# A change to a kernel

A Trainium2 kernel in raw Bass. Each change is traced through the code before it is run; then its result is given, and at the end why.

## The inputs

From the reference program:

~~~python
D_MODEL = 1024
BATCH = 1
SEQ = 256
DEPTH = 1
RWKV_HEADS = 8
RWKV_HEAD_DIM = 64
RWKV_WIDTH = RWKV_HEADS * RWKV_HEAD_DIM
DECAY_LORA = 64
ICLR_LORA = 64
GN_EPS = 64e-5
ATT_HEADS = 8
ATT_HEAD_DIM = 64
ATT_WIDTH = ATT_HEADS * ATT_HEAD_DIM
KV_LATENT = 128
IDX_HEADS = 8
IDX_HEAD_DIM = 64
TOPK_MAX = 256
Q_BLOCK = 128
NUM_BUCKETS = 32
MAX_DISTANCE = 128
NORM_EPS = 1e-6
COL_SIZES = (RWKV_WIDTH, RWKV_WIDTH, RWKV_WIDTH, DECAY_LORA, ICLR_LORA, RWKV_WIDTH,
             ATT_WIDTH, KV_LATENT, ATT_WIDTH, IDX_HEADS * IDX_HEAD_DIM, IDX_HEAD_DIM, IDX_HEADS,
             D_MODEL, D_MODEL)
N_SHIFT = 3 * RWKV_WIDTH + DECAY_LORA + ICLR_LORA
N_IN = sum(COL_SIZES)
CHUNK = 64
HG_HEADS = 8
HG_DK = 128
HG_DV = D_MODEL // HG_HEADS
HG_KW = HG_HEADS * HG_DK
HG_VW = HG_HEADS * HG_DV
FOX_HEADS = 8
FOX_DH = 128
FOX_W = FOX_HEADS * FOX_DH
MEM_LEN = 256
MEM_HEADS = 4
MEM_DH = D_MODEL // MEM_HEADS
D_FF = 2816
N_BRANCH = 2
EPS = 1e-6
IN_COLS = sum(IN_SPLITS)
def setup_inputs(seed=0):
    out = dict(first_inputs(seed))
    for name, value in second_inputs(seed + 1).items():
        if name != "x":
            out[name + "_2"] = value
    return out
def setup_inputs(seed=0):
    import zlib
    import numpy as np
    out = dict(_drawn_inputs(seed))
    spreads = {}
    factors = {'ada_b': 3.415,
     'norm_g': 3.047,
     'w2': 6.171,
     'k_k': 37.719,
     'k_a': 4.816,
     'lnx_g': 21.274,
     'lnx_b': 46.533,
     'kv_norm_g': 8.0,
     'rel_bias': 4.063,
     'b_gate_2': 8.0,
     'ffn2_pre_g_2': 3.097,
     'ffn2_post_g_2': 4.234}
    for name, (base, spread) in spreads.items():
        noise = np.random.default_rng([zlib.crc32(name.encode()), seed]).standard_normal(out[name].shape)
        drawn = base * np.exp(spread * noise) if base else spread * noise
        out[name] = __import__('jax').numpy.asarray(drawn.astype(out[name].dtype))
    for name, factor in factors.items():
        out[name] = (out[name] * factor).astype(out[name].dtype)
    return out
~~~

## The kernel

This version passes the check below. Parts that the changes do not touch are left out, as marked.

~~~python
import math
from contextlib import ExitStack
import numpy as np
import concourse.bass as bass
from concourse import mybir
F32 = mybir.dt.float32
F32R = mybir.dt.float32r
U32 = mybir.dt.uint32
ALU = mybir.AluOpType
# ... lines 10 to 16 stand in the diff
for _n, _w in [("c", 8), ("norm_g", 8), ("ada_b", 24), ("shift_mu", 13), ("w0", 4), ("a0", 4), ("k_k", 4),
               ("k_a", 4), ("r_k", 4), ("lnx_g", 4), ("lnx_b", 4), ("ffn1_pre_g_2", 8), ("mix_pre_g_2", 8),
               ("hg_lb_logits_2", 16), ("hg_norm_g_2", 8), ("b_gate_2", 16), ("mem_pre_g_2", 8),
               ("mem_kv_g_2", 8), ("ffn2_pre_g_2", 8), ("fox_f_bias_2", 1)]:
    VEC[_n] = (sum(w for _, w in VEC.values()), _w)
NVEC = sum(w for _, w in VEC.values())
# ... lines 23 to 52 left out
class Engine:
    def __init__(self, sem, serial):
        self.sem, self.serial, self.n, self.ops, self.seen = sem, serial, 0, [], {}
    def __call__(self, fn, *waits, inc=True):
        if self.serial and self.n:
            waits += (self.last(),)
        self.wait(*waits)
        if inc:
            self.n += 1
        self.ops.append((fn, self.sem if inc else None))
        return (self.sem, self.n)
    def wait(self, *waits):
        for w in waits:
            for sem, v in (w if isinstance(w, list) else [w]):
                if v > self.seen.get(sem.name, 0):
                    self.seen[sem.name] = v
                    self.ops.append((None, (sem, v)))
    def last(self):
        return (self.sem, self.n)
    def play(self, eng):
        for fn, s in self.ops:
# ... lines 74 to 77 left out
            elif isinstance(s, tuple):
                fn(eng).then_inc(*s)
            else:
                fn(eng).then_inc(s, 1)
class Loader:
    def __init__(self):
        self.q, self.count = Engine(None, False), {}
    def __call__(self, out, in_, sem, *waits):
        self.q.wait(*waits)
        self.q.ops.append((lambda e: e.dma_start(out, in_), (sem, 16)))
        self.count[sem.name] = self.count.get(sem.name, 0) + 16
        return (sem, self.count[sem.name])
def program(nc, I, consts, vecs, out):
    ctx = ExitStack()
    with ctx:
# ... lines 93 to 101 left out
        glob = Scope()
        V, A, G, T = (Engine(sem(n), s) for n, s in
# ... lines 104 to 108 left out
        s_raw = [sem(f"s_raw{i}") for i in range(NRAW)]
        s_misc = sem("s_misc")
# ... lines 111 to 119 stand in the diff
        st = glob("st", [P, 16])
        PS = [ctx.enter_context(nc.psum_tensor(f"ps{i}", [P, 512], F32)) for i in range(8)]
        free = [[] for _ in range(8)]
        turn = {"main": 0, "side": 0}
        BANKS = {"main": [0, 1, 2, 3], "side": [4, 5, 6, 7]}
        def bank(kind):
# ... lines 126 to 137 left out
        def enter():
            f = fence()
            for e in (V, A, G):
                e.wait(f)
            return f
        def tt(E, o, a, b, op, *w):
            return E(lambda e: e.tensor_tensor(o, a, b, op), *w)
        def ts(E, o, a, s1, s2, op0, op1, *w):
            if op1 is None:
                return E(lambda e: e.tensor_scalar(o, a, s1, None, op0), *w)
            return E(lambda e: e.tensor_scalar(o, a, s1, s2, op0, op1), *w)
        def stt(o, a, s, b, op0, op1, *w):
            return V(lambda e: e.scalar_tensor_tensor(out=o, in0=a, scalar=s, in1=b, op0=op0, op1=op1), *w)
        def act(o, a, f, *w, **kw):
            return A(lambda e: e.activation(o, a, f, **kw), *w)
        def cp(E, o, a, *w):
            if E is A:
                return act(o, a, ACT.Copy, *w)
            return E(lambda e: e.tensor_copy(o, a), *w)
        def mm(o, l, r, start, stop, *w, inc=False, skip=False):
            return T(lambda e: e.matmul(o, l, r, start=start, stop=stop, skip_group_check=skip), *w, inc=inc)
        def mm3(o, l, r, start, stop, *w, inc=False):
            mm(o, l[0], r[0], start, False, *w)
            mm(o, l[0], r[1], False, False)
            return mm(o, l[1], r[0], False, stop, inc=inc)
        def tr(o, a, *w, inc=False):
            return T(lambda e: e.transpose(o, a, ident), *w, inc=inc)
# ... lines 165 to 258 stand in the diff
            r = st[:, col:col + 2]
            a = act(r, r, ACT.Sqrt, scale=1.0 / n, bias=C("eps", eps, 1))
            return V(lambda e: e.reciprocal(r, r), a)
        class Ready:
            def __init__(self, hi, lo):
                self.p, self.tok = (hi, lo), [[] for _ in range(hi.shape[1])]
        h_ = Ready(*hT)
# ... lines 266 to 306 left out
        def run(gen):
            for _ in gen:
                pass
# ... lines 310 to 316 left out
        def post_evac(y, yg, t, n, p, m):
            c = slice(n * 512, n * 512 + 512)
            v = cp(V, y[:, t, c], p, m)
            tt(G, yg[:, t, c], y[:, t, c], row[:, c], ALU.mult, row_tok[0], v)
            return act(p, p, ACT.Square, v, accum_out=st[:, 8 + 2 * t + n:9 + 2 * t + n])
        def post(yg, t, half):
            a, g = A.last(), G.last()
            r = st[:, 12 + t:13 + t]
            v = tt(V, r, st[:, 8 + 2 * t:9 + 2 * t], st[:, 9 + 2 * t:10 + 2 * t], ALU.add, a)
# ... lines 326 to 328 left out
            row_free[0] = [g]
            return stt(x[:, t, :], yg[:, t, :], r, x[:, t, :], ALU.mult, ALU.add, g)
# ... lines 331 to 365 stand in the diff
            if pt is None:
# ... lines 367 to 369 left out
            for g in range(0, len(heads), 4):
                for t in range(2):
                    n = 128 * nkt[t]
                    for h0 in range(0, 4, 2):
                        b = bank("side")
                        T.wait(free[b])
# ... lines 376 to 419 left out
        for e in (V, A):
            e.wait(t_vec)
        first = {}
        def load_first():
            first["x"] = load(x[:, :, :], I["x"].rearrange("a (t p) d -> p (a t) d", p=P), s_const)
            first["con"] = load(con[:, :], consts, s_const)
            for e in (V, A, G, T):
                e.wait(first["con"])
        do(load_first)
        B1 = Scope()
        za = B1("za", [P, 4, 256])
        zb = B1("zb", [P, 4, 256])
        qq = B1("qq", [P, 8, 256])
# ... lines 433 to 437 left out
        gab = B1("gab", [P, 16, 256])
# ... lines 439 to 454 left out
        cs = B1("cs", [P, 8])
# ... lines 456 to 462 left out
        a = act(cs[:, :], vcol("c", 0, 8), ACT.Sigmoid)
        v = tt(V, cs[:, :], cs[:, :], vcol("c", 0, 8), ALU.mult, a)
        V(lambda e: e.memset(ones1[:, :], 1.0))
# ... lines 466 to 477 stand in the diff
                b = bank("main")
                o, w = PS[b][:, 0:2], free[b]
            for f in range(2):
                m = mm(o[:, f:f + 1], acc[:, z, f * 128:f * 128 + 128], ones1[:, :], True, True, v, w, inc=True)
            acc_free[z] = row_free[0] = [m]
            if j == 7:
                v = tt(V, mod[:, 0:16], PS[bmod][:, 0:16], vcol("ada_b", 0, 16), ALU.add, m)
                stt(hsc[:, :], mod[:, 8:16], 1.0, vcol("norm_g", 0, 8), ALU.add, ALU.mult)
# ... lines 486 to 493 stand in the diff
            if j in (3, 5):
                do(lambda: next(first["n"]))
        def first_norm():
            run(first["n"])
            load_small()
        do(first_norm)
        w_in = I["w_in"].rearrange("a r n -> (a r) n")
# ... lines 501 to 522 left out
        def shifted(t0):
            def evac(j0, p, m):
                n = p.shape[1]
                z = ((t0 + j0) // 2) % 2
                u, d = R["u"][:, z, 0:n, :], R["d"][:, z, 0:n, :]
                a = cp(A, u, p, m, V.last())
                tt(V, d[:, :, 1:256], u[:, :, 0:255], u[:, :, 1:256], ALU.subtract, a)
                v = ts(V, d[:, :, 0:1], u[:, :, 0:1], -1.0, None, ALU.mult, None)
                R["tok"] = V.last()
                for j in range(n):
                    f = t0 + j0 + j
                    v = stt(R["rkv"][:, f, :], d[:, j, :], vcol("shift_mu", f), u[:, j, :], ALU.mult, ALU.add)
# ... lines 535 to 544 stand in the diff
            sq = kt
            t = act(wa[0:64, :], wa[0:64, :], ACT.Tanh, V.last())
            for dst, p0, cb in ((lw, 0, "w0"), (a, 64, "a0")):
                for f in range(0, 4, 2):
                    b = bank("side")
# ... lines 550 to 776 left out
        def silu_fm(dst, t0):
            def evac(j0, p, m):
                a = act(dst[:, t0 + j0:t0 + j0 + 2, :], p, ACT.Sigmoid, m)
                return tt(V, dst[:, t0 + j0:t0 + j0 + 2, :], dst[:, t0 + j0:t0 + j0 + 2, :], p, ALU.mult, a)
            return evac
        def copy_fm(dst, t0):
            return lambda j0, p, m: cp(V, dst[:, t0 + j0:t0 + j0 + p.shape[1], :], p, m)
        def sig_fm(dst, t0, bias=None):
            def evac(j0, p, m):
                if bias is None:
                    return act(dst[:, t0 + j0:t0 + j0 + 2, :], p, ACT.Sigmoid, m)
                for j in range(2):
# ... lines 789 to 812 stand in the diff
            DS[0] = Scope()
# ... lines 814 to 894 left out
            yield from attention(S, "d", list(range(8)), logits, lambda t: wk[t][:, :],
                                 lambda h, kt_: lat[:, kt_, :], (1, 2), outp,
                                 qq[:, :, :].rearrange("p (j k) t -> p j k t", k=2))
        g_rw = rwkv()
        g_ds = dsa()
# ... lines 900 to 920 stand in the diff
            SC[0].close()
            v = tt(V, R["bonus"][:, :, :], R["bonus"][:, :, :], za[:, :, :], ALU.mult, R["yT"])
            v = cp(V, za[:, :, :], R["bonus"][:, :, :])
# ... lines 924 to 928 left out
            YA["b"] = Ready(Y_("ybhi", [P, 4, 256], F32R), Y_("yblo", [P, 4, 256], F32R))
            k = split(YA["a"].p[0][:, :, :], YA["a"].p[1][:, :, :], za[:, :, :])
            YA["a"].tok = [[k, A.last()]] * 4
            R["yb"] = za
        do(finish_a)
        beside(g_ds)
# ... lines 935 to 946 stand in the diff
        finish(g_ds)
        def finish_b():
            DS[0].close()
            k = split(YA["b"].p[0][:, :, :], YA["b"].p[1][:, :, :], za[:, :, :], V.last())
            YA["b"].tok = [[k, A.last()]] * 4
# ... lines 952 to 954 left out
        def br_b(t0):
            def evac(j0, p, m):
                f = t0 + j0
                o = gab[:, 8 + f:10 + f, :]
                k = tt(V, o, o, p, ALU.mult, m)
                tt(V, o, o, gab[:, f:f + 2, :], ALU.add)
                q = split(hT[0][:, f:f + 2, :], hT[1][:, f:f + 2, :], o, V.last(), T.last())
                h_.tok[f] = h_.tok[f + 1] = [q, A.last()]
                return k
            return evac
        pa_slabs(I["w_pb"], "b", br_b)
        w_o = I["w_o"].rearrange("a r n -> (a r) n")
        def wo_evac(t0):
            def evac(j0, p, m):
                z = (t0 // 2) % 2
                for j in range(2):
                    v = ts(V, YA["m"][:, z, j, :], p[:, j, :], gate[:, t0 + j:t0 + j + 1], None, ALU.mult, None, m,
                           YA.get(z, []))
                b = bank("side")
                for j in range(2):
                    for t in range(2):
                        m = tr(PS[b][:, t * 256 + j * 128:t * 256 + j * 128 + 128], YA["m"][:, z, j, t * 128:t * 128 + 128],
                               v, free[b], inc=True)
                YA[z] = [m]
                o = x[:, :, t0 * 128:t0 * 128 + 256]
# ... lines 980 to 991 stand in the diff
                r = st[:, t:t + 1]
                act(gab[:, 4 * t:4 * t + 4, :].rearrange("p f t -> p (f t)"), x[:, t, :], ACT.Square, v, accum_out=r)
                a = act(r, r, ACT.Sqrt, scale=1.0 / 1024, bias=C("eps", 0, 1))
                V(lambda e, r=r: e.reciprocal(r, r), a)
                k = stt(x[:, t, :], x[:, t, :], r, row[:, :], ALU.mult, ALU.mult, row_tok[0])
# ... lines 997 to 1001 left out
        def ffn(tag, w_in_, w_down, pre, post_row):
            wv = w_in_.rearrange("a r n -> (a r) n")
            wd = w_down.rearrange("a r n -> (a r) n")
            L = {}
# ... lines 1006 to 1033 left out
            for u in range(11):
                def evac(t, p, m, u=u):
                    r = st[:, t:t + 1]
                    a = act(L["sg"][:, t, :], p[:, 0:256], ACT.Silu, m, L["r"], scale=r)
                    v = stt(L["ac"][:, u % 2, t, :], p[:, 256:512], r, L["sg"][:, t, :], ALU.mult, ALU.mult, a,
                            L.get("acfree", []))
# ... lines 1040 to 1073 stand in the diff
            do(end)
        ffn("1", I["ffn1_w_in_2"], I["ffn1_w_down_2"], "ffn1_pre_g_2", "ffn1_post_g_2")
        w2 = I["w_in_2"].rearrange("a r n -> (a r) n")
        Z = {}
# ... lines 1078 to 1098 left out
        def f_evac(t0):
            def evac(j0, p, m):
                a = act(Z["k"][:, t0:t0 + 2, :], p, ACT.Sigmoid, m)
                for j in range(2):
                    f = t0 + j
                    v = ts(V, Z["E"][:, f, :], Z["k"][:, f, :], Z["lb"][:, 1, f:f + 1], Z["lb"][:, 0, f:f + 1],
                           ALU.mult, ALU.add, a)
                ts(V, Z["k"][:, t0:t0 + 2, :], Z["E"][:, t0:t0 + 2, :], -1.0, 1.0, ALU.mult, ALU.add)
# ... lines 1107 to 1122 stand in the diff
            AD = H("AD", [P, 8, 2, 128])
            AX_ = H("AXc", [P, 8, 128])
            a = act(E[:, :, :], E[:, :, :], ACT.Ln, V.last())
            for f in range(8):
                v = V(lambda e, f=f: e.tensor_tensor_scan(b_[:, f, :], C("reset"), E[:, f, :], 0.0, ALU.mult, ALU.add), a)
            zt = G(lambda e: e.memset(AD[:, :, :, :], 0.0))
# ... lines 1129 to 1132 left out
            ev = E[:, :, :].rearrange("p f t -> p (f t)")
            def masked(l, lhs, rhs, tok):
# ... lines 1135 to 1140 left out
                per = 4 if l is None else 8
# ... lines 1142 to 1201 left out
            for t in range(2):
                for f in range(0, 8, 4):
# ... lines 1204 to 1210 left out
                    v = cp(V, o_[:, t, f * 128:f * 128 + 512], PS[b][:, :], m)
                    free[b] = [v]
                yield
            junk = E[:, 0:4, :].rearrange("p f t -> p (f t)")
# ... lines 1215 to 1221 stand in the diff
                    for t in range(2):
                        m = tr(PS[b][:, j * 256 + t * 128:j * 256 + t * 128 + 128], o_[:, t, (f + j) * 128:(f + j) * 128 + 128],
                               v, free[b], inc=True)
                for j in range(2):
                    k = stt(Z["ga"][:, f + j, :], PS[b][:, j * 256:j * 256 + 256], vcol("hg_norm_g_2", f + j),
                            Z["ga"][:, f + j, :], ALU.mult, ALU.mult, m)
                free[b] = [k]
            yield
# ... lines 1230 to 1246 stand in the diff
                k = act(xx, p[0:8, 0, :], ACT.Identity, m, bias=vec[0:8, VEC["fox_f_bias_2"][0]:VEC["fox_f_bias_2"][0] + 1])
                act(t1, xx, ACT.Abs)
                act(t1, t1, ACT.Exp, scale=-1.0)
                a = act(t1, t1, ACT.Ln, bias=C("one", 0, 1, rows=8))
                stt(xx, xx, 0.0, t1, ALU.min, ALU.subtract, a)
# ... lines 1252 to 1258 stand in the diff
            Z["H"].close()
# ... lines 1260 to 1262 left out
            Z["oa"] = Ready(F("oahi", [P, 8, 256], F32R), F("oalo", [P, 8, 256], F32R))
            k = split(Z["oa"].p[0][:, :, :], Z["oa"].p[1][:, :, :], Z["ga"][:, :, :], V.last())
# ... lines 1265 to 1267 left out
        def fox():
# ... lines 1269 to 1276 left out
            yield from attention(Z["A"], "f", list(range(8)), logits, mask,
                                 lambda h, kt_: Z["vb"][:, kt_, h * 128:h * 128 + 128], (1, 2), outp)
        g_f = fox()
        def tm_view(key, f0=0):
            return Z[key][:, f0:f0 + 8, :].rearrange("p f t -> p (f t)").rearrange("p (t n) -> p t n", t=2)
        def sig_gate(t0):
# ... lines 1283 to 1289 stand in the diff
            def evac(j0, p, m):
                o = Z["gt"][:, t0:t0 + 2, :]
# ... lines 1292 to 1298 stand in the diff
            Z["oa"].tok = [[k, A.last()]] * 8
            Z["mem"] = load(tm_view("kb"), I["mem_2"].rearrange("a (t p) d -> p (a t) d", p=P), s_misc, fence())
        do(split_b)
        def br2b(t0):
            def evac(j0, p, m):
                o = Z["gt"][:, 8 + t0:10 + t0, :]
                k = tt(V, o, o, p, ALU.mult, m)
                tt(V, o, o, Z["gt"][:, t0:t0 + 2, :], ALU.add)
                q = split(hT[0][:, t0:t0 + 2, :], hT[1][:, t0:t0 + 2, :], o, V.last())
                h_.tok[t0] = h_.tok[t0 + 1] = [q, A.last()]
# ... lines 1309 to 1320 stand in the diff
        def mem_norm():
            early_sqrt()
            yield
            yield from norm(tm_view("qb"), None, tm_view("kb"), "mem_kv_g_2", Z["mem"], dst=Z["oa"])
# ... lines 1325 to 1328 left out
        def mix_end():
            for t in range(2):
                post(tm_view("gt"), t, False)
                yield
            load_row("mem_post_g_2")
            yield from norm(tm_view("gt"), None, x, "mem_pre_g_2", V.last())
# ... lines 1335 to 1344 stand in the diff
            red = Z["A"]("mred", [P, 2, 3, 4])
            t0 = [V.last(), A.last()]
            for t in range(2):
                for h0 in (0, 2):
                    b = bank("side")
# ... lines 1350 to 1377 left out
            for f in range(0, 8, 2):
# ... lines 1379 to 1385 left out
                a = cp(A, hi, i, m)
                q = tt(V, lo, i, hi, ALU.subtract, a)
                Z["oa"].tok[f] = Z["oa"].tok[f + 1] = [a, q]
                free[b] = [q]
            early_sqrt()
# ... lines 1391 to 1397 stand in the diff
        def mem_end():
            for t in range(2):
                post(tm_view("kb"), t, False)
            Z["A"].close()
# ... lines 1402 to 1409 left out
        load.q.wait(t_out, (s_misc, load.count[s_misc.name]))
        block = ctx.enter_context(nc.Block())
        @block.sync
        def _(e):
            load.q.play(e)
        @block.vector
        def _(e):
            V.play(e)
        @block.scalar
        def _(e):
            A.play(e)
        @block.gpsimd
        def _(e):
            G.play(e)
        @block.tensor
        def _(e):
# ... lines 1426 to 1455 left out
~~~

## The check

Each version is built for the chip and then run in the instruction-level simulator with its race detector on. The run must end, and the outputs must be finite and agree with the reference within bounds. A version can fail by a data race, a semaphore race, a deadlock, NaN or inf, wrong values, a read of memory that it has not written, or a refusal by the build. The simulator fills memory that was never written with NaN and refuses most reads of bytes that still belong to an earlier tile.

## Change 1, to the kernel above

~~~diff
--- before.py
+++ after.py
@@ -10,7 +10,7 @@
 ACT = mybir.ActivationFunctionType
 AX = mybir.AxisListType
 P = 128
-NRAW, NHL = 3, 3
+NRAW, NHL = 4, 3
 NEG = -1.0e30
 GONE = -3.0e38
 VEC = {}
@@ -111,9 +111,9 @@
         s_out = sem("s_out")
         con = glob("con", [P, NCON])
         vec = glob("vec", [P, NVEC])
-        raw = [glob(f"raw{i}", [P, 2048]) for i in range(NRAW)]
-        whi = [glob(f"whi{i}", [P, 2048], F32R) for i in range(NHL)]
-        wlo = [glob(f"wlo{i}", [P, 2048], F32R) for i in range(NHL)]
+        raw = [glob(f"raw{i}", [P, 1024]) for i in range(NRAW)]
+        whi = [glob(f"whi{i}", [P, 1024], F32R) for i in range(NHL)]
+        wlo = [glob(f"wlo{i}", [P, 1024], F32R) for i in range(NHL)]
         x = glob("x", [P, 2, 1024])
         hT = [glob("hThi", [P, 8, 256], F32R), glob("hTlo", [P, 8, 256], F32R)]
         row = glob("row", [P, 1024])
@@ -165,94 +165,104 @@
         def split(hi, lo, a, *w):
             t = cp(A, hi, a, *w)
             return tt(V, lo, a, hi, ALU.subtract, t)
-        tasks = []
-        def slab(parts, fn, shape, plain=False):
-            tasks.append(("slab", parts, fn, shape, plain))
-        side = [None]
-        raw_tok = [None]
-        def beside(gen):
+        tasks, slabs = [], []
+        def slab(parts, shape, plain=False):
+            slabs.append((parts, shape, plain))
+        side = []
+        step_turn = [0]
+        def beside(*gens):
             def go():
-                side[0] = gen
-            tasks.append(("do", go))
-        def finish(gen):
+                side[:] = [[g, 0] for g in gens]
+            tasks.append(go)
+        def advance():
+            for _ in side:
+                s = side[step_turn[0] % len(side)]
+                step_turn[0] += 1
+                s[1] -= 1
+                if s[1] <= 0:
+                    try:
+                        s[1] = next(s[0]) or 1
+                        return
+                    except StopIteration:
+                        s[1] = 0
+        def finish(*gens):
             def go():
-                for _ in gen:
-                    pass
-            tasks.append(("do", go))
+                left = list(gens)
+                while left:
+                    for g in list(left):
+                        try:
+                            next(g)
+                        except StopIteration:
+                            left.remove(g)
+            tasks.append(go)
         def do(fn):
-            tasks.append(("do", fn))
-        def fmslab(w, c0, n, fn, plain=False):
-            slab([(None, w[:, c0:c0 + n].rearrange("(k p) n -> p k n", p=P))], fn, (8, n), plain)
+            tasks.append(fn)
+        def fmslab(w, c0, n, fn):
+            for c in range(c0, c0 + n, 128):
+                slab([(None, w[:, c:c + 128].rearrange("(k p) n -> p k n", p=P))], (8, 128))
+            tasks.append(fn)
         def tmslabs(w, cols, fn):
-            for kh in range(2):
+            for kh in range(4):
                 parts, o = [], 0
                 for c0, n in cols:
-                    parts.append(((o, n), w[kh * 512:(kh + 1) * 512, c0:c0 + n].rearrange("(k p) n -> p k n", p=P)))
+                    parts.append(((o, n), w[kh * 256:(kh + 1) * 256, c0:c0 + n].rearrange("(k p) n -> p k n", p=P)))
                     o += n
-                slab(parts, lambda hi, lo, kh=kh: fn(kh, hi, lo), (4, o))
-        def run_tasks():
-            slabs = [t for t in tasks if t[0] == "slab"]
-            dma_tok, lo_tok, hi_tok, pe_tok = [None] * len(slabs), [None] * len(slabs), [None] * len(slabs), [None] * len(slabs)
-            def view(buf, shape):
-                k, n = shape
-                return buf[:, 0:k * n].rearrange("p (k n) -> p k n", k=k)
-            def release(i):
-                if slabs[i][4]:
-                    return pe_tok[i] and [pe_tok[i]]
-                return lo_tok[i] and [lo_tok[i], hi_tok[i]]
-            def fetch(i):
-                _, parts, _, shape, _ = slabs[i]
-                w = release(i - NRAW) if i >= NRAW else []
+                slab(parts, (2, o))
+                tasks.append(lambda kh=kh: fn(kh))
+        ring = {"fetched": 0, "split": 0, "taken": 0}
+        dma_tok, lo_tok, hi_tok, use_tok = {}, {}, {}, {}
+        place = {}
+        def view(buf, shape):
+            k, n = shape
+            return buf[:, 0:k * n].rearrange("p (k n) -> p k n", k=k)
+        def prefetch():
+            while ring["fetched"] < len(slabs):
+                i = ring["fetched"]
+                parts, shape, _ = slabs[i]
+                old, w = i - NRAW, []
+                if old >= 0:
+                    if (use_tok if slabs[old][2] else lo_tok).get(old) is None:
+                        return
+                    w = [use_tok[old]] if slabs[old][2] else [lo_tok[old], hi_tok[old]]
                 dst = view(raw[i % NRAW], shape)
                 for sel, src in parts:
                     d = dst if sel is None else dst[:, :, sel[0]:sel[0] + sel[1]]
                     dma_tok[i] = load(d, src, s_raw[i % NRAW], *w)
-            order = [i for i, t in enumerate(slabs) if not t[4]]
-            place = {i: n for n, i in enumerate(order)}
-            def split_slab(i):
-                n = slabs[i][3][0] * slabs[i][3][1]
-                c = place[i]
-                r, h, l = raw[i % NRAW], whi[c % NHL], wlo[c % NHL]
-                w = [pe_tok[order[c - NHL]]] if c >= NHL else []
-                hi_tok[i] = cp(A, h[:, 0:n], r[:, 0:n], dma_tok[i], *w)
-                lo_tok[i] = tt(G, l[:, 0:n], r[:, 0:n], h[:, 0:n], ALU.subtract, hi_tok[i])
-            fetched = done = 0
-            def prefetch():
-                nonlocal fetched
-                while fetched < len(slabs) and (fetched < NRAW or release(fetched - NRAW)):
-                    fetch(fetched)
-                    fetched += 1
-            i = 0
+                ring["fetched"] += 1
+        def split_ahead(upto):
+            while ring["split"] < min(upto, len(slabs)):
+                i = ring["split"]
+                if not slabs[i][2]:
+                    c = len(place)
+                    before = [j for j in place if place[j] == c - NHL]
+                    if i >= ring["fetched"] or (before and before[0] not in use_tok):
+                        return
+                    place[i] = c
+                    n = slabs[i][1][0] * slabs[i][1][1]
+                    r, h, l = raw[i % NRAW], whi[c % NHL], wlo[c % NHL]
+                    hi_tok[i] = cp(A, h[:, 0:n], r[:, 0:n], dma_tok[i], *[use_tok[j] for j in before])
+                    lo_tok[i] = tt(G, l[:, 0:n], r[:, 0:n], h[:, 0:n], ALU.subtract, hi_tok[i])
+                    prefetch()
+                ring["split"] += 1
+        def take():
+            i = ring["taken"]
+            ring["taken"] += 1
+            prefetch()
+            split_ahead(i + NHL)
+            if slabs[i][2]:
+                V.wait(dma_tok[i])
+                return view(raw[i % NRAW], slabs[i][1])
+            T.wait(hi_tok[i], lo_tok[i])
+            c = place[i] % NHL
+            return view(whi[c], slabs[i][1]), view(wlo[c], slabs[i][1])
+        def give():
+            i = ring["taken"] - 1
+            use_tok[i] = V.last() if slabs[i][2] else T.last()
+        def run_tasks():
             prefetch()
             for t in tasks:
-                if t[0] == "do":
-                    t[1]()
-                    continue
-                prefetch()
-                while done < min(i + 3, len(slabs)):
-                    if not slabs[done][4]:
-                        c = place[done]
-                        if done >= fetched or (c >= NHL and pe_tok[order[c - NHL]] is None):
-                            break
-                        split_slab(done)
-                        prefetch()
-                    done += 1
-                sh = t[3]
-                if t[4]:
-                    raw_tok[0] = dma_tok[i]
-                    t[2](view(raw[i % NRAW], sh))
-                    pe_tok[i] = V.last()
-                    i += 1
-                    continue
-                else:
-                    c = place[i]
-                    T.wait(hi_tok[i], lo_tok[i])
-                    r = t[2](view(whi[c % NHL], sh), view(wlo[c % NHL], sh))
-                for _ in r or ():
-                    if side[0] is not None:
-                        next(side[0], None)
-                pe_tok[i] = T.last()
-                i += 1
+                for _ in t() or ():
+                    advance()
         def rms_rows(src, n, col, junk, *w, eps=0):
             for t in range(2):
                 act(junk, src[:, t, :], ACT.Square, *w, accum_out=st[:, col + t:col + t + 1])
@@ -331,35 +341,44 @@
         def early_sqrt():
             act(st[:, 15:16], C("eps", 0, 1), ACT.Sqrt)
         tm_banks = {}
-        def tm_out(key, lhs, kt0, nk, last, hi, lo, evac, kind="main"):
-            lhs, tok = lhs.p, lhs.tok
-            yield from tm_out_(key, lhs, tok, kt0, nk, last, hi, lo, evac, kind)
-        def tm_out_(key, lhs, tok, kt0, nk, last, hi, lo, evac, kind):
-            if kt0 == 0:
+        def tm_out(key, lhs, kh, evac, kind="main"):
+            if kh == 0:
                 tm_banks[key] = [bank(kind), bank(kind)]
             bs = tm_banks[key]
-            n = hi.shape[2]
-            for t in range(2):
-                for k in range(nk):
-                    l = [z[:, kt0 + k, t * 128:t * 128 + 128] for z in lhs]
-                    end = last and k == nk - 1
-                    m = mm3(PS[bs[t]][:, 0:n], l, (hi[:, k, :], lo[:, k, :]), kt0 + k == 0, end,
-                            *(free[bs[t]] if kt0 + k == 0 else []), tok[kt0 + k], inc=(k == nk - 1))
-                if last:
-                    free[bs[t]] = [evac(t, PS[bs[t]][:, 0:n], m)]
+            hi, lo = take()
+            for t in range(2):
+                for k in range(2):
+                    kk = 2 * kh + k
+                    l = [z[:, kk, t * 128:t * 128 + 128] for z in lhs.p]
+                    m = mm3(PS[bs[t]][:, :], l, (hi[:, k, :], lo[:, k, :]), kk == 0, kk == 7,
+                            *(free[bs[t]] if kk == 0 else []), lhs.tok[kk], inc=(k == 1))
+                if t == 1:
+                    give()
+                if kh == 3:
+                    free[bs[t]] = [evac(t, PS[bs[t]][:, :], m)]
                 yield
-        def fm_tiles(hi, lo, cols, rhs, evac, nk=8, kind="main"):
-            for j0 in range(0, len(cols), 2):
+        held = [None]
+        def fm_tiles(n, rhs, evac, nk=8, kind="main", hold=False):
+            per = 8 // nk
+            for j0 in range(0, n, 2):
                 b = bank(kind)
-                part = cols[j0:j0 + 2]
-                for j, c0 in enumerate(part):
+                w = min(2, n - j0)
+                for j in range(j0, j0 + w):
+                    if j % per == 0:
+                        held[0] = take()
+                    hi, lo = held[0]
+                    c0 = (j % per) * 128
                     for k in range(nk):
-                        m = mm3(PS[b][:, j * 256:j * 256 + 256], (hi[:, k, c0:c0 + 128], lo[:, k, c0:c0 + 128]),
+                        m = mm3(PS[b][:, (j - j0) * 256:(j - j0) * 256 + 256], (hi[:, k, c0:c0 + 128], lo[:, k, c0:c0 + 128]),
                                 (rhs.p[0][:, k, :], rhs.p[1][:, k, :]), k == 0, k == nk - 1, free[b], rhs.tok[k],
                                 inc=(k == nk - 1))
-                        if k == 3 or (k == 7 and j + 1 < len(part)):
+                        if k % 2 == 1 and not (k == nk - 1 and (j == j0 + w - 1 or (j + 1) % per == 0)):
                             yield
-                free[b] = [evac(j0, PS[b][:, 0:256 * len(part)].rearrange("p (j t) -> p j t", t=256), m)]
+                    if ((j + 1) % per == 0 or j == n - 1) and not (hold and j == n - 1):
+                        give()
+                        if j < j0 + w - 1:
+                            yield
+                free[b] = [evac(j0, PS[b][:, 0:256 * w].rearrange("p (j t) -> p j t", t=256), m)]
                 yield
         def attention(S, tag, heads, logits, mask, vt, nkt, outp, pt=None):
             z = [S(f"z{t}{tag}", [P, 4, 128 * nkt[t]]) for t in range(2)]
@@ -466,12 +485,17 @@
         bmod = 3
         acc_free = [[], []]
         ada = I["ada_w"].rearrange("a r n -> (a r) n")
-        def ada_cols(j, w):
+        def ada_cols(j):
             z = j % 2
             o = acc[:, z, :]
-            v = ts(V, o, w[:, 0, :], cs[:, 0:1], None, ALU.mult, None, raw_tok[0], acc_free[z])
-            for k in range(1, 8):
-                v = stt(o, w[:, k, :], cs[:, k:k + 1], o, ALU.mult, ALU.add)
+            for kh in range(2):
+                w = take()
+                for k in range(4):
+                    if kh + k == 0:
+                        v = ts(V, o, w[:, 0, :], cs[:, 0:1], None, ALU.mult, None, acc_free[z])
+                    else:
+                        v = stt(o, w[:, k, :], cs[:, 4 * kh + k:4 * kh + k + 1], o, ALU.mult, ALU.add)
+                give()
             if j < 8:
                 o, w = PS[bmod][:, 2 * j:2 * j + 2], []
             else:
@@ -486,8 +510,12 @@
                 free[bmod] = [v]
             if j >= 8:
                 free[b] = [tt(V, gate[:, 2 * j - 16:2 * j - 14], o, vcol("ada_b", 2 * j, 2), ALU.add, m)]
+        def ada_slabs(j):
+            for kh in range(2):
+                slab([(None, ada[512 * kh:512 * kh + 512, 256 * j:256 * j + 256].rearrange("(k p) n -> p k n", p=P))], (4, 256), True)
+            tasks.append(lambda: ada_cols(j))
         for j in range(8):
-            fmslab(ada, 256 * j, 256, lambda w, j=j: ada_cols(j, w), True)
+            ada_slabs(j)
             if j == 3:
                 do(lambda: first.update(n=norm(xn0, tmp0, x, "norm_g", first["x"], bias=lambda f: mod[:, f:f + 1],
                                                scale=lambda f: hsc[:, f:f + 1])))
@@ -535,10 +563,10 @@
                 return a
             return evac
         def rkv_cols(j):
-            fmslab(w_in, 256 * j, 256, lambda hi, lo: fm_tiles(hi, lo, [0, 128], h_, shifted(2 * j)))
+            fmslab(w_in, 256 * j, 256, lambda: fm_tiles(2, h_, shifted(2 * j)))
         rkv_cols(2)
         rkv_cols(3)
-        fmslab(w_in, 1536, 128, lambda hi, lo: fm_tiles(hi, lo, [0], h_, shifted(12)))
+        fmslab(w_in, 1536, 128, lambda: fm_tiles(1, h_, shifted(12)))
         def rwkv():
             r, k, v_, wa = R["rkv"][:, 0:4, :], R["rkv"][:, 4:8, :], R["rkv"][:, 8:12, :], R["rkv"][:, 12, :]
             AR, bt, kt, c, lw, a, kkn = (R[n] for n in ("AR", "bt", "kt", "c", "lw", "a", "kkn"))
@@ -789,24 +817,31 @@
                     a = act(dst[:, t0 + j0 + j, :], p[:, j, :], ACT.Sigmoid, m, bias=vcol(bias, t0 + j0 + j))
                 return a
             return evac
-        def ki_cols(hi, lo):
+        def ki_cols():
             def evac(j0, p, m):
                 cp(V, kiT[64:128, :], p[64:128, 0, :], m)
                 return cp(V, kiT[0:64, :], p[0:64, 1, :])
-            yield from fm_tiles(hi, lo, [0, 64], h_, evac)
+            yield from fm_tiles(2, h_, evac, hold=True)
+            hi, lo = held[0]
             b = bank("main")
             for t in range(2):
                 for k in range(8):
                     m = mm3(PS[b][:, t * 8:t * 8 + 8], [z[:, k, t * 128:t * 128 + 128] for z in hT],
-                            (hi[:, k, 128:136], lo[:, k, 128:136]), k == 0, k == 7, free[b], inc=(k == 7))
+                            (hi[:, k, 64:72], lo[:, k, 64:72]), k == 0, k == 7, free[b], inc=(k == 7))
+            give()
             free[b] = [cp(V, wi[:, :, :], PS[b][:, 0:16].rearrange("p (t h) -> p t h", t=2), m)]
-        def ckv_cols(hi, lo):
+        def ckv_cols():
+            hi, lo = take()
             b = bank("main")
             for t in range(2):
                 for k in range(8):
                     m = mm3(PS[b][:, t * 128:t * 128 + 128], [z[:, k, t * 128:t * 128 + 128] for z in hT],
                             (hi[:, k, :], lo[:, k, :]), k == 0, k == 7, free[b], inc=(k == 7))
+                    if k % 4 == 3 and k + t < 8:
+                        yield
+            give()
             free[b] = [cp(V, lat[:, :, :], PS[b][:, 0:256].rearrange("p (t c) -> p t c", t=2), m)]
+            yield
         DS = [None]
         def dsa():
             RW_done = R["yT"]
@@ -900,21 +935,22 @@
         def col(c0, fn, n=256):
             fmslab(w_in, c0, n, fn)
         def gate_col(j):
-            col(3912 + 256 * j, lambda hi, lo: fm_tiles(hi, lo, [0, 128], h_, sig_fm(gab, 2 * j)))
+            col(3912 + 256 * j, lambda: fm_tiles(2, h_, sig_fm(gab, 2 * j)))
         beside(g_rw)
         for j in (4, 5, 0, 1):
             rkv_cols(j)
         do(lambda: R.update({"r and v": True}))
         col(2688, ckv_cols, 128)
         for j in range(2):
-            col(1664 + 256 * j, lambda hi, lo, j=j: fm_tiles(hi, lo, [0, 128], h_, silu_fm(za, 2 * j)))
+            col(1664 + 256 * j, lambda j=j: fm_tiles(2, h_, silu_fm(za, 2 * j)))
         for j in range(2):
-            col(2816 + 256 * j, lambda hi, lo, j=j: fm_tiles(hi, lo, [0, 128], h_, silu_fm(zb, 2 * j)))
+            col(2816 + 256 * j, lambda j=j: fm_tiles(2, h_, silu_fm(zb, 2 * j)))
         for j in range(2):
             gate_col(j)
         for j in range(4):
-            col([2176, 2432, 3328, 3584][j], lambda hi, lo, j=j: fm_tiles(hi, lo, [0, 128], h_, copy_fm(qq, 2 * j)))
-        col(3776, ki_cols, 192)
+            col([2176, 2432, 3328, 3584][j], lambda j=j: fm_tiles(2, h_, copy_fm(qq, 2 * j)))
+        fmslab(w_in, 3776, 128, lambda: None)
+        fmslab(w_in, 3840, 128, ki_cols)
         finish(g_rw)
         YA = {}
         def finish_a():
@@ -935,12 +971,12 @@
         for j in range(2, 8):
             gate_col(j)
             if j < 6:
-                fmslab(ada, 256 * (j + 6), 256, lambda w, j=j: ada_cols(j + 6, w), True)
+                ada_slabs(j + 6)
         def pa_slabs(w, key, evac):
             wv = w.rearrange("a r n -> (a r) n")
-            for n in range(2):
-                slab([(None, wv[:, n * 512:n * 512 + 512].rearrange("(k p) n -> p k n", p=P))],
-                     lambda hi, lo, n=n: fm_tiles(hi, lo, [0, 128, 256, 384], YA[key], evac(4 * n), nk=4), (4, 512))
+            for n in range(4):
+                slab([(None, wv[:, n * 256:n * 256 + 256].rearrange("(k p) n -> p k n", p=P))], (4, 256))
+            tasks.append(lambda: fm_tiles(8, YA[key], evac(0), nk=4))
         def br_a(t0):
             return lambda j0, p, m: tt(V, gab[:, t0 + j0:t0 + j0 + 2, :], gab[:, t0 + j0:t0 + j0 + 2, :], p, ALU.mult, m)
         pa_slabs(I["w_pa"], "a", br_a)
@@ -980,12 +1016,12 @@
                 free[b] = [tt(V, o, o, PS[b][:, :].rearrange("p (t n) -> p t n", t=2), ALU.add, m)]
                 return v
             return evac
-        def wo_cols(j, hi, lo):
+        def wo_cols(j):
             if j == 0:
                 YA["m"] = za[:, :, :].rearrange("p (z j) t -> p z j t", z=2)
-            return fm_tiles(hi, lo, [0, 128], h_, wo_evac(2 * j))
+            return fm_tiles(2, h_, wo_evac(2 * j))
         for j in range(4):
-            fmslab(w_o, 256 * j, 256, lambda hi, lo, j=j: wo_cols(j, hi, lo))
+            fmslab(w_o, 256 * j, 256, lambda j=j: wo_cols(j))
         def after_block1():
             v = V.last()
             for t in range(2):
@@ -1040,34 +1076,34 @@
                     if t == 1:
                         L["pend2"] = (u, v)
                     return v
-                def unit(kh, hi, lo, u=u, ev=evac):
-                    run(tm_out(f"f{tag}{u}", h_, kh * 4, 4, kh == 1, hi, lo, ev))
-                    if kh == 0:
+                def unit(kh, u=u, ev=evac):
+                    run(tm_out(f"f{tag}{u}", h_, kh, ev))
+                    if kh == 1:
                         turn_over()
-                    else:
+                    elif kh == 3:
                         L["pend"] = L["pend2"]
                 tmslabs(wv, [(256 * u, 256), (2816 + 256 * u, 256)], unit)
-            def down(i, hi, lo):
-                if i == 0:
+            def down(kk):
+                if kk == 0:
                     turn_over()
                     L["bk"] = [bank("main") for _ in range(4)]
                     T.wait([V.last(), A.last()])
                     early_sqrt()
+                hi, lo = take()
                 for t in range(2):
                     for n in range(2):
                         b = L["bk"][2 * t + n]
-                        for k in range(2):
-                            kk = 2 * i + k
-                            m = mm3(PS[b][:, :], [z[:, kk, t * 128:t * 128 + 128] for z in L["aT"]],
-                                    (hi[:, k, n * 512:n * 512 + 512], lo[:, k, n * 512:n * 512 + 512]), kk == 0, kk == 21,
-                                    free[b] if kk == 0 else [], inc=(k == 1))
-                        if i == 10:
+                        m = mm3(PS[b][:, :], [z[:, kk, t * 128:t * 128 + 128] for z in L["aT"]],
+                                (hi[:, 0, n * 512:n * 512 + 512], lo[:, 0, n * 512:n * 512 + 512]), kk == 0, kk == 21,
+                                free[b] if kk == 0 else [], inc=(kk == 21 or t + n == 2))
+                        if kk == 21:
                             free[b] = [post_evac(L["y"], L["yg"], t, n, PS[b][:, :], m)]
-                    if i == 10:
+                    if kk == 21:
                         post(L["yg"], t, True)
-            for i in range(11):
-                slab([(None, wd[256 * i:256 * i + 256, :].rearrange("(k p) n -> p k n", p=P))],
-                     lambda hi, lo, i=i: down(i, hi, lo), (2, 1024))
+                give()
+            for kk in range(22):
+                slab([(None, wd[128 * kk:128 * kk + 128, :].rearrange("(k p) n -> p k n", p=P))], (1, 1024))
+                tasks.append(lambda kk=kk: down(kk))
             def end():
                 L["S"].close()
                 enter()
@@ -1107,16 +1143,16 @@
                 return a
             return evac
         for j in range(4):
-            fmslab(w2, 1024 + 256 * j, 256, lambda hi, lo, j=j: fm_tiles(hi, lo, [0, 128], h_, f_evac(2 * j)))
+            fmslab(w2, 1024 + 256 * j, 256, lambda j=j: fm_tiles(2, h_, f_evac(2 * j)))
         for j in range(4):
-            fmslab(w2, 256 * j, 256, lambda hi, lo, j=j: fm_tiles(hi, lo, [0, 128], h_, (lambda t0: lambda j0, p, m: silu_fm(Z["q"], t0)(j0, p, m))(2 * j)))
+            fmslab(w2, 256 * j, 256, lambda j=j: fm_tiles(2, h_, (lambda t0: lambda j0, p, m: silu_fm(Z["q"], t0)(j0, p, m))(2 * j)))
         def tm_copy(key, dst):
             for n in range(2):
                 def evac(t, p, m, n=n):
                     return cp(V, dst()[:, t, n * 512:n * 512 + 512], p, m)
                 yield n, evac
         for n, ev in tm_copy("i", lambda: Z["i"]):
-            tmslabs(w2, [(2048 + 512 * n, 512)], lambda kh, hi, lo, n=n, ev=ev: tm_out(f"i{n}", h_, kh * 4, 4, kh == 1, hi, lo, ev))
+            tmslabs(w2, [(2048 + 512 * n, 512)], lambda kh, n=n, ev=ev: tm_out(f"i{n}", h_, kh, ev))
         def hgrn():
             b_, q_, k_, E = Z["b"], Z["q"], Z["k"], Z["E"]
             H = Z["H"]
@@ -1215,7 +1251,8 @@
             rms_rows(o_, 1024, 6, junk, v, T.last())
             for t in range(2):
                 v = ts(V, o_[:, t, :], o_[:, t, :], st[:, 6 + t:7 + t], None, ALU.mult, None)
-            yield
+            while not Z.get("ga done"):
+                yield
             for f in range(0, 8, 2):
                 b = bank("side")
                 for j in range(2):
@@ -1230,17 +1267,18 @@
         g_h = hgrn()
         beside(g_h)
         for j in range(4):
-            fmslab(w2, 3072 + 256 * j, 256, lambda hi, lo, j=j: fm_tiles(hi, lo, [0, 128], h_, silu_fm(Z["ga"], 2 * j)))
+            fmslab(w2, 3072 + 256 * j, 256, lambda j=j: fm_tiles(2, h_, silu_fm(Z["ga"], 2 * j)))
+        do(lambda: Z.update({"ga done": True}))
         def scaled(key, t0, s):
             return lambda j0, p, m: act(Z[key][:, t0:t0 + 2, :], p, ACT.Copy, m, scale=s)
         for j in range(4):
-            fmslab(w2, 4096 + 256 * j, 256, lambda hi, lo, j=j: fm_tiles(hi, lo, [0, 128], h_,
+            fmslab(w2, 4096 + 256 * j, 256, lambda j=j: fm_tiles(2, h_,
                                                                          scaled("qb", 2 * j, 1.0 / math.sqrt(128))))
         for j in range(4):
-            fmslab(w2, 5120 + 256 * j, 256, lambda hi, lo, j=j: fm_tiles(hi, lo, [0, 128], h_, copy_fm(Z["kb"], 2 * j)))
+            fmslab(w2, 5120 + 256 * j, 256, lambda j=j: fm_tiles(2, h_, copy_fm(Z["kb"], 2 * j)))
         for n, ev in tm_copy("v", lambda: Z["vb"]):
-            tmslabs(w2, [(6144 + 512 * n, 512)], lambda kh, hi, lo, n=n, ev=ev: tm_out(f"v{n}", h_, kh * 4, 4, kh == 1, hi, lo, ev))
-        def fb_cols(hi, lo):
+            tmslabs(w2, [(6144 + 512 * n, 512)], lambda kh, n=n, ev=ev: tm_out(f"v{n}", h_, kh, ev))
+        def fb_cols():
             def evac(j0, p, m):
                 lf = Z["lf"]
                 xx, t1, nc_ = lf[:, 0, :], lf[:, 1, :], lf[:, 2, :]
@@ -1252,7 +1290,7 @@
                 V(lambda e: e.tensor_tensor_scan(nc_, C("one", rows=8), xx, 0.0, ALU.mult, ALU.add))
                 ts(V, lf[:, 3, :], nc_, -1.0, None, ALU.mult, None)
                 return k
-            return fm_tiles(hi, lo, [0], h_, evac)
+            return fm_tiles(1, h_, evac)
         fmslab(w2, 7168, 128, fb_cols)
         finish(g_h)
         def end_hgrn():
@@ -1283,7 +1321,7 @@
             return lambda j0, p, m: sig_fm(Z["gt"], t0, "b_gate_2")(j0, p, m)
         beside(g_f)
         for j in range(8):
-            fmslab(w2, 7176 + 256 * j, 256, lambda hi, lo, j=j: fm_tiles(hi, lo, [0, 128], h_, sig_gate(2 * j)))
+            fmslab(w2, 7176 + 256 * j, 256, lambda j=j: fm_tiles(2, h_, sig_gate(2 * j)))
         wba = I["w_branch_a_2"].rearrange("a r n -> (a r) n")
         wbb = I["w_branch_b_2"].rearrange("a r n -> (a r) n")
         def br2a(t0):
@@ -1292,7 +1330,7 @@
                 return tt(V, o, o, p, ALU.mult, m)
             return evac
         for j in range(4):
-            fmslab(wba, 256 * j, 256, lambda hi, lo, j=j: fm_tiles(hi, lo, [0, 128], Z["oa"], br2a(2 * j)))
+            fmslab(wba, 256 * j, 256, lambda j=j: fm_tiles(2, Z["oa"], br2a(2 * j)))
         finish(g_f)
         def split_b():
             k = split(Z["oa"].p[0][:, :, :], Z["oa"].p[1][:, :, :], Z["ga"][:, :, :], V.last(), T.last())
@@ -1309,12 +1347,12 @@
                 return k
             return evac
         for j in range(4):
-            fmslab(wbb, 256 * j, 256, lambda hi, lo, j=j: fm_tiles(hi, lo, [0, 128], Z["oa"], br2b(2 * j)))
+            fmslab(wbb, 256 * j, 256, lambda j=j: fm_tiles(2, Z["oa"], br2b(2 * j)))
         wout = I["w_out_2"].rearrange("a r n -> (a r) n")
         def post_slabs(w, key, lhs, y, yg):
             for n in range(2):
-                tmslabs(w, [(512 * n, 512)], lambda kh, hi, lo, n=n: tm_out(
-                    f"{key}{n}", lhs(), kh * 4, 4, kh == 1, hi, lo, lambda t, p, m: post_evac(tm_view(y), tm_view(yg), t, n, p, m)))
+                tmslabs(w, [(512 * n, 512)], lambda kh, n=n: tm_out(
+                    f"{key}{n}", lhs(), kh, lambda t, p, m: post_evac(tm_view(y), tm_view(yg), t, n, p, m)))
         wkv = I["w_mkv_2"].rearrange("a r n -> (a r) n")
         wmq = I["w_mq_2"].rearrange("a r n -> (a r) n")
         wmo = I["w_mo_2"].rearrange("a r n -> (a r) n")
@@ -1335,10 +1373,10 @@
         g_e = mix_end()
         beside(g_e)
         for j in range(4):
-            fmslab(wkv, 256 * j, 256, lambda hi, lo, j=j: fm_tiles(hi, lo, [0, 128], Z["oa"], copy_fm(Z["kb"], 2 * j)))
+            fmslab(wkv, 256 * j, 256, lambda j=j: fm_tiles(2, Z["oa"], copy_fm(Z["kb"], 2 * j)))
         finish(g_e)
         for j in range(4):
-            fmslab(wmq, 256 * j, 256, lambda hi, lo, j=j: fm_tiles(hi, lo, [0, 128], h_, scaled("qb", 2 * j, 1.0 / 16)))
+            fmslab(wmq, 256 * j, 256, lambda j=j: fm_tiles(2, h_, scaled("qb", 2 * j, 1.0 / 16)))
         def mem_attention():
             z = [Z["gt"][:, 4 * t:4 * t + 4, :] for t in range(2)]
             pt = Z["gt"][:, 8:16, :].rearrange("p (j k) t -> p j k t", k=2)
@@ -1391,7 +1429,7 @@
         g_a = mem_attention()
         beside(g_a)
         for n, ev in tm_copy("mv", lambda: Z["vb"]):
-            tmslabs(wkv, [(1024 + 512 * n, 512)], lambda kh, hi, lo, n=n, ev=ev: tm_out(f"mv{n}", Z["oa"], kh * 4, 4, kh == 1, hi, lo, ev))
+            tmslabs(wkv, [(1024 + 512 * n, 512)], lambda kh, n=n, ev=ev: tm_out(f"mv{n}", Z["oa"], kh, ev))
         do(lambda: Z.update({"v done": True}))
         finish(g_a)
         post_slabs(wmo, "wmo", lambda: Z["oa"], "qb", "kb")
~~~

### Trace

1. Hunks in order.
- `NRAW` 3 to 4: four `raw` buffers, four `s_raw` semaphores.
- `raw`, `whi`, `wlo` shrink from [P, 2048] to [P, 1024].
- Task engine: `slabs` listed apart from `tasks`; new `prefetch`, `split_ahead`, `take`, `give`, `advance`; tokens `dma_tok`, `hi_tok`, `lo_tok`, `use_tok`.
- `tm_out`: four slabs (2, 512); `fm_tiles`: takes slabs itself, more yields.
- `ada_cols`, `ada_slabs`: two plain (4, 256) slabs per j.
- `rkv_cols` and later call sites: new signature, 128-column slabs.
- `ki_cols`: slabs at 3776 and 3840, `hold=True`; `ckv_cols` yields.
- `pa_slabs`: four (4, 256) slabs, one task.
- `unit`, `down`: 22 slabs (1, 1024).
- `hgrn`: spins on "ga done".

2. Space. Before: 9 × 8 KiB = 72 KiB per partition. After: 10 × 4 KiB = 40 KiB. Every slab shape, (8,128), (2,512), (4,256), (1,1024), is 1024 elements and fits exactly.

3. Does each take match its slab? `fmslab(w, c0, 256)` makes 2 slabs; `fm_tiles(2)` has `per = 8 // 8 = 1` and takes at j = 0, 1. `pa_slabs`: `per = 2`, takes at j = 0, 2, 4, 6, `c0` = 0 or 128, `give` after odd j; 4 slabs, 4 takes. `tmslabs`: 4 slabs, 4 tasks. `down`: 22 and 22. `ki`: the first task `lambda: None` takes nothing, `ki_cols` takes both. All tasks and slabs are appended in matching order, and `give` always follows its own `take` before the next.

4. Is `place[i]` set and the slab fetched at `take`? First 16 slabs are plain (ada j = 0..7). At take(i), `prefetch` needs `use_tok[i-4]`, given earlier; slabs up to i+3 get fetched. `split_ahead(i + 3)` meets slab 16 at take(14): old = 12, plain, given, so fetched; `place[16] = 0`. Middle trip, non-plain i: its `before` is three non-plain places back, given; slab i-4 was split or, if plain, given, so `prefetch` has fetched i. The pointer `ring["split"]` cannot be stuck below i, since each earlier slab was already taken. `run_tasks` calls `prefetch()` before `load_first`, so four slab loads precede x and con on the queue; they have `w = []` and wait on nothing.

5. Raw slot reuse. The load of slab i waits `[lo_tok[old], hi_tok[old]]`, the two readers, or `use_tok[old] = V.last()` for plain. In `ada_cols` the last vector instruction before `give()` is the `stt` on `w[:, 3, :]`, which increments. Semaphore `s_raw[i % 4]`: two-part slabs add 32 and `dma_tok[i]` is the full count; the next load on that semaphore waits on readers that waited on that count. No partial count can meet the wait.

6. `whi`/`wlo` reuse. `hi_tok[i]` waits `use_tok[j] = T.last()`, which is (sem, n) of the last incrementing matmul, so the last matmul on the slab must increment. `fm_tiles`: `inc=(k == nk - 1)`, then `give()` with no slab matmul after. `tm_out`: `inc=(k == 1)` at t = 1. `down`: `t + n == 2` only at t = n = 1, the last one. `ckv_cols`, `ki_cols`: `inc=(k == 7)`. The Trainium skill, TensorE page, states that matmuls finish in program order, so one increment covers the earlier ones. The write to `wlo` by G waits `hi_tok[i]`, which waited on that token: ordered through ScalarE.

7. Deadlock on the in-order load queue? A slab load waits only on tokens of instructions already emitted, and `split_ahead` returns where a token is missing. Every wait points backwards in emission order, so no cycle forms from these lines.

8. Indices of `ki`. Before, slab columns 3776..3967, tiles at offsets 0 and 64: columns 3776..3903 and 3840..3967. Now the two slabs are exactly those. `wi` read offset 128:136 = 3904..3911; now 64:72 of the 3840 slab = 3904..3911. Held slab: the next `take` follows `give()`, so it is not overwritten early. `ada`: row 512·kh + 128·k + p pairs with `cs[:, 4*kh+k]`. `tm_out`: row 256·kh + 128·k pairs with `kk = 2*kh+k`; start at kk = 0, stop at 7; bank width 512 equals slab width. `down`: row 128·kk with `aT[:, kk]`. `pa`: `evac(0)` with j0 = 0, 2, 4, 6 equals the old `4n + j0`. All agree.

9. PSUM groups. `tm_out` holds two main banks over four tasks; only side work runs between, and `unit` calls `turn_over()` at kh = 1, the same half-way point as before (its body is left out). In `ckv_cols`, the t = 1 start clears the bank's bits after t = 0 is complete; data stays. The new yields let side work in, which by the printed lines uses `bank("side")`.

10. Pacing of side generators. `advance` steps once per yield (`next(...) or 1`); after exhaustion `next` raises again and is caught. Old `fm_tiles` with two tiles, nk = 8: yields at j0 k3, k7, j1 k3, end = 4. New: j0 k1, k3, k5, after give, j1 k1, k3, k5, end = 8. Side work now advances twice as fast against main tasks, so any side read of a main result ordered only by emission could now come first.
- `hgrn` reads `Z["ga"]`, filled by 4 tasks (32 yields): closed by `while not Z.get("ga done")`; the writer `tt(V, ...)` and the reader `stt` share serial V.
- `rwkv`: flag "r and v" exists; its test is left out. It ends with `finish(g_rw)`.
- `mem_attention`: flag "v done" exists; its test is left out.
- `mix_end` writes `hT` through `norm` and uses `gt`, `x`; the main tasks beside it read `Z["oa"]` and write `Z["kb"]`. Disjoint on the printed lines.
- `fox` beside 8 gate tasks and 4 `wba` tasks: it reads `qb`, `kb`, `vb`, all written before `finish(g_h)`. `split_b` reads `Z["ga"]` after `finish(g_f)`, which suggests `outp` writes `ga`; `outp` is left out. The earlier reader of `ga`, the `split` in `end_hgrn`, is emitted before any fox step at either pace.
- `dsa` beside gates, ada 8..11 and `pa_slabs("a")`: `finish_b` reads `za`, so dsa writes it; `finish_a` reads it first, before `beside(g_ds)`. `ada_cols` has no yield, unchanged.

11. A stale side generator. `side` keeps the finished generator until the next `beside`; it only raises StopIteration. `step_turn % len(side)` runs only inside `for _ in side`, so an empty list divides nothing. `do` tasks: `lambda: next(first["n"])` returns a bare yield's None if `norm` yields bare (left out); dict `update` returns None; `end` and the like return None. `ki_cols` and `ckv_cols` are generators, `fb_cols` and `wo_cols` return one.

12. Removed waits. `raw_tok[0]` becomes `V.wait(dma_tok[i])` in `take`. `T.wait(hi_tok, lo_tok)` is kept. In `down`, matmuls for kk < 21 lose increments nobody waited on; at kk = 21 each `m` increments before `post_evac`. No new operand types or engines appear.

13. Weighing. No fault follows from the printed lines. The riskiest new access in the ring is the overwrite of `whi`/`wlo` three places later, closed by `use_tok[i] = T.last()` after an incrementing matmul; the riskiest in pacing is the earlier read of `Z["ga"]`, closed by the "ga done" spin. The remaining risk is a side generator, in omitted lines, that relied on the slower pace. The version is expected to pass.

Verdict before the run: it passes the check (chance of passing: 72 in 100).

### Result

The version passed the check.

## Why change 1 passed

A near version read memory that it had not written, or went out of bounds:

~~~text
RuntimeError: Attempt to read data for sbuf tensor ga (id: 90) accessed memory that's potentially conflicting with
  - aTlo1 (line 99, 
~~~

From that version to this one:

~~~diff
--- before.py
+++ after.py
@@ -1252,5 +1252,6 @@
             for t in range(2):
                 v = ts(V, o_[:, t, :], o_[:, t, :], st[:, 6 + t:7 + t], None, ALU.mult, None)
-            yield
+            while not Z.get("ga done"):
+                yield
             for f in range(0, 8, 2):
                 b = bank("side")
@@ -1268,4 +1269,5 @@
         for j in range(4):
             fmslab(w2, 3072 + 256 * j, 256, lambda j=j: fm_tiles(2, h_, silu_fm(Z["ga"], 2 * j)))
+        do(lambda: Z.update({"ga done": True}))
         def scaled(key, t0, s):
             return lambda j0, p, m: act(Z[key][:, t0:t0 + 2, :], p, ACT.Copy, m, scale=s)
~~~

The version could most easily have broken in the pacing of side generators. A two-tile `fm_tiles` call went from 4 yields to 8, and `run_tasks` calls `advance()` once per yield, so `hgrn` runs about twice as far per main task. Its last stage reads `Z["ga"][:, f + j, :]` in the `stt` with `hg_norm_g_2`; that buffer is filled by the four `silu_fm(Z["ga"], 2 * j)` tasks, 32 yields in all. The rule comes from the code: instructions are queued in emission order and a wait can only name a token already emitted, so a reader emitted before its writer cannot wait for it. `while not Z.get("ga done"): yield` holds `hgrn` until `Z.update({"ga done": True})`, the task after the four writers. Serial V then orders the `stt` after the `tt` of `silu_fm`, which waits on the `act`.

The near version has a bare `yield` there. Its message names a read of `ga` on bytes still belonging to `aTlo1`: part of `ga` was read before any write under that name. The message does not name the instruction; the `stt` is the only read of `ga` in `hgrn` after the changed `yield`. The kernel before the change had the same bare `yield` and was likely protected only by the slower pace.

The trace in hindsight. The forecast was right. Step 10 decided it: the recount gives 4 yields before, 8 after, 32 over the four `ga` tasks, and it closed the early read with the "ga done" spin, the line the near version lacked. Steps 9, 10 and 11 rested on left-out lines: the body of `turn_over`, the tests of "r and v" and "v done", `outp`, what `dsa` writes, the `serial` flag given to V, and the value `norm` yields. The pass settles these doubts for the simulator's check with these inputs; the chip is not run.

To carry over. When a change adds yields to tasks that pace a side generator in a kernel that queues instructions in emission order, list each buffer the side generator reads from those tasks and find the flag or `finish` that keeps the read emitted after the write.
